# Recurrence chain: the next chunk's state-independent matmuls and transposes moved into the current chunk's steps, with new PSUM placement, double-buffered key tiles and new semaphores

A Trainium2 kernel in raw Bass, reviewed for correctness before it was run.

## The reference

~~~python
import jax, jax.numpy as jnp
from jax import lax
import numpy as np
D_MODEL = 2048
BATCH = 1
SEQ = 512
DEPTH = 1
D_MIX = D_MODEL
HEAD_DIM = 64
RWKV_WIDTH = D_MIX // 2
FOX_WIDTH = D_MIX - RWKV_WIDTH
RWKV_HEADS = RWKV_WIDTH // HEAD_DIM
FOX_HEADS = FOX_WIDTH // HEAD_DIM
DECAY_LORA = max(32, int(round(1.8 * D_MODEL ** 0.5 / 32)) * 32)
ICLR_LORA = max(32, int(round(1.8 * D_MODEL ** 0.5 / 32)) * 32)
GATE_LORA = max(32, int(round(0.6 * D_MODEL ** 0.8 / 32)) * 32)
RWKV_COLS = 3 * RWKV_WIDTH + DECAY_LORA + ICLR_LORA + GATE_LORA
FOX_COLS = 3 * FOX_WIDTH + FOX_HEADS
N_IN = RWKV_COLS + FOX_COLS
D_FF = -(-(8 * D_MODEL) // (3 * 256)) * 256
PLE_DIM = 256
BLOCK_Q = 128
RMS_EPS = 1e-6
GN_EPS = 64e-5
kernel_name = "rwkv7_fox_hybrid_layer"
def rmsnorm(x, g, eps=RMS_EPS):
    xf = x.astype(jnp.float32)
    y = xf * lax.rsqrt(jnp.mean(xf * xf, axis=-1, keepdims=True) + eps)
    return (y * g.astype(jnp.float32)).astype(x.dtype)
def token_shift(u):
    return jnp.pad(u, ((0, 0), (1, 0), (0, 0)))[:, :-1]
def rwkv7_scan(r, w, k, v, kk, a):
    b, s, h, n = r.shape
    seq_first = lambda t: jnp.swapaxes(t, 0, 1)
    def step(state, inp):
        r_t, w_t, k_t, v_t, kk_t, a_t = inp
        sa = jnp.einsum('bhvk,bhk->bhv', state, -kk_t)
        state = (state * w_t[:, :, None, :]
                 + sa[..., None] * (kk_t * a_t)[:, :, None, :]
                 + v_t[..., None] * k_t[:, :, None, :])
        y_t = jnp.einsum('bhvk,bhk->bhv', state, r_t)
        return state, y_t
    state0 = jnp.zeros((b, h, n, n), jnp.float32)
    _, y = lax.scan(step, state0, tuple(seq_first(t) for t in (r, w, k, v, kk, a)))
    return seq_first(y)
def rwkv7_mix(u, mu, w0, w2, a0, a2, g2, k_k, k_a, r_k, lnx_g, lnx_b):
    b, s, _ = u.shape
    u = (u + (token_shift(u) - u) * mu).astype(jnp.float32)
    r, k, v, xw, xa, xg = jnp.split(
        u, np.cumsum([RWKV_WIDTH, RWKV_WIDTH, RWKV_WIDTH, DECAY_LORA, ICLR_LORA]).tolist(), axis=-1)
    w_log = -jax.nn.softplus(-(w0 + jnp.tanh(xw) @ w2)) - 0.5
    decay = jnp.exp(-jnp.exp(w_log))
    a = jax.nn.sigmoid(a0 + xa @ a2)
    g = jax.nn.sigmoid(xg) @ g2
    heads = lambda t: t.reshape(b, s, RWKV_HEADS, HEAD_DIM)
    kk = heads(k * k_k)
    kk = kk / jnp.maximum(jnp.linalg.norm(kk, axis=-1, keepdims=True), 1e-12)
    k = k * (1.0 + (a - 1.0) * k_a)
    rh, kh, vh = heads(r), heads(k), heads(v)
    y = rwkv7_scan(rh, heads(decay), kh, vh, kk, heads(a))
    mean = jnp.mean(y, axis=-1, keepdims=True)
    var = jnp.mean(jnp.square(y - mean), axis=-1, keepdims=True)
    y = ((y - mean) * lax.rsqrt(var + GN_EPS)).reshape(b, s, RWKV_WIDTH) * lnx_g + lnx_b
    bonus = jnp.sum(rh * kh * r_k, axis=-1, keepdims=True) * vh
    y = (y + bonus.reshape(b, s, RWKV_WIDTH)) * g
    return y
def fox_mix(u, q_norm_g, k_norm_g, fgate_b):
    b, s, _ = u.shape
    q, k, v, f_raw = jnp.split(u, [FOX_WIDTH, 2 * FOX_WIDTH, 3 * FOX_WIDTH], axis=-1)
    heads = lambda t: t.reshape(b, s, FOX_HEADS, HEAD_DIM).astype(jnp.float32)
    q = rmsnorm(heads(q), q_norm_g)
    k = rmsnorm(heads(k), k_norm_g)
    v = heads(v)
    log_f = jax.nn.log_sigmoid(f_raw.astype(jnp.float32) + fgate_b)
    c = jnp.cumsum(log_f, axis=1).transpose(0, 2, 1)
    scale = HEAD_DIM ** -0.5
    outs = []
    for blk in range(s // BLOCK_Q):
        s0, s1 = blk * BLOCK_Q, (blk + 1) * BLOCK_Q
        scores = jnp.einsum('bqhd,bkhd->bhqk', q[:, s0:s1], k[:, :s1]) * scale
        bias = c[:, :, s0:s1, None] - c[:, :, None, :s1]
        causal = jnp.arange(s1)[None, :] <= (s0 + jnp.arange(BLOCK_Q))[:, None]
        scores = jnp.where(causal, scores + bias, -jnp.inf)
        probs = jax.nn.softmax(scores, axis=-1)
        outs.append(jnp.einsum('bhqk,bkhd->bqhd', probs, v[:, :s1]))
    return jnp.concatenate(outs, axis=1).reshape(b, s, FOX_WIDTH)
def setup_inputs(seed: int = 0) -> dict:
    key = jax.random.key(seed)
    ks = jax.random.split(key, 32)
    nrm = lambda k, shape, sc: jax.random.normal(k, shape, jnp.float32) * sc
    uni = lambda k, shape, lo, hi: jax.random.uniform(k, shape, jnp.float32, lo, hi)
    L = DEPTH
    return {
        "x": nrm(ks[0], (BATCH, SEQ, D_MODEL), 1.0),
        "p": nrm(ks[1], (DEPTH, BATCH, SEQ, PLE_DIM), 1.0),
        "attn_norm_g": 1.0 + nrm(ks[2], (L, D_MODEL), 0.02),
        "w_in": nrm(ks[3], (L, D_MODEL, N_IN), D_MODEL ** -0.5),
        "shift_mu": uni(ks[4], (L, RWKV_COLS), 0.0, 1.0),
        "w0": uni(ks[5], (L, RWKV_WIDTH), -6.0, 1.0),
        "w2": nrm(ks[6], (L, DECAY_LORA, RWKV_WIDTH), 0.5 * DECAY_LORA ** -0.5),
        "a0": nrm(ks[7], (L, RWKV_WIDTH), 0.1),
        "a2": nrm(ks[8], (L, ICLR_LORA, RWKV_WIDTH), 0.5 * ICLR_LORA ** -0.5),
        "g2": nrm(ks[9], (L, GATE_LORA, RWKV_WIDTH), GATE_LORA ** -0.5),
        "k_k": 0.85 + nrm(ks[10], (L, RWKV_WIDTH), 0.05),
        "k_a": 1.0 + nrm(ks[11], (L, RWKV_WIDTH), 0.05),
        "r_k": nrm(ks[12], (L, RWKV_HEADS, HEAD_DIM), 0.1),
        "lnx_g": 1.0 + nrm(ks[13], (L, RWKV_WIDTH), 0.02),
        "lnx_b": nrm(ks[14], (L, RWKV_WIDTH), 0.02),
        "q_norm_g": 1.0 + nrm(ks[15], (L, HEAD_DIM), 0.02),
        "k_norm_g": 1.0 + nrm(ks[16], (L, HEAD_DIM), 0.02),
        "fgate_b": uni(ks[17], (L, FOX_HEADS), 1.0, 6.0),
        "w_out": nrm(ks[18], (L, D_MIX, D_MODEL), D_MIX ** -0.5),
        "ffn_norm_g": 1.0 + nrm(ks[19], (L, D_MODEL), 0.02),
        "w_gate": nrm(ks[20], (L, D_MODEL, D_FF), D_MODEL ** -0.5),
        "w_up": nrm(ks[21], (L, D_MODEL, D_FF), D_MODEL ** -0.5),
        "w_down": nrm(ks[22], (L, D_FF, D_MODEL), D_FF ** -0.5),
        "ple_proj": nrm(ks[23], (L, PLE_DIM, D_MODEL), PLE_DIM ** -0.5),
        "ple_norm_g": 1.0 + nrm(ks[24], (L, D_MODEL), 0.02),
        "ple_gate_norm_g": 1.0 + nrm(ks[25], (L, D_MODEL), 0.02),
        "ple_gate_w": nrm(ks[26], (L, D_MODEL, D_MODEL), D_MODEL ** -0.5),
        "ple_gate_b": nrm(ks[27], (L, D_MODEL), 0.02),
    }
def reference(x, p, attn_norm_g, w_in, shift_mu, w0, w2, a0, a2, g2, k_k, k_a, r_k,
              lnx_g, lnx_b, q_norm_g, k_norm_g, fgate_b, w_out, ffn_norm_g, w_gate,
              w_up, w_down, ple_proj, ple_norm_g, ple_gate_norm_g, ple_gate_w, ple_gate_b):
    h = x
    for i in range(DEPTH):
        u = rmsnorm(h, attn_norm_g[i]) @ w_in[i]
        u_rwkv, u_fox = u[..., :RWKV_COLS], u[..., RWKV_COLS:]
        y_rwkv = rwkv7_mix(u_rwkv, shift_mu[i], w0[i], w2[i], a0[i], a2[i], g2[i],
                           k_k[i], k_a[i], r_k[i], lnx_g[i], lnx_b[i])
        y_fox = fox_mix(u_fox, q_norm_g[i], k_norm_g[i], fgate_b[i])
        y = jnp.concatenate([y_rwkv, y_fox], axis=-1).astype(h.dtype)
        h = h + y @ w_out[i]
        hn = rmsnorm(h, ffn_norm_g[i])
        h = h + (jax.nn.silu(hn @ w_gate[i]) * (hn @ w_up[i])) @ w_down[i]
        e = rmsnorm(p[i] @ ple_proj[i], ple_norm_g[i])
        gate = jax.nn.sigmoid(rmsnorm(h, ple_gate_norm_g[i]) @ ple_gate_w[i] + ple_gate_b[i])
        h = h + gate * e
    return h
_drawn_inputs = setup_inputs
def setup_inputs(seed=0):
    import zlib
    import numpy as np
    out = dict(_drawn_inputs(seed))
    spreads = {}
    factors = {'attn_norm_g': 3.745,
     'w2': 6.316,
     'a0': 3.718,
     'k_k': 24.826,
     'k_a': 2.961,
     'lnx_g': 46.332,
     'lnx_b': 49.682,
     'q_norm_g': 8.0,
     'k_norm_g': 8.0,
     'ffn_norm_g': 4.532,
     'ple_norm_g': 56.64,
     'ple_gate_norm_g': 64.0,
     'ple_gate_b': 64.0}
    for name, (base, spread) in spreads.items():
        noise = np.random.default_rng([zlib.crc32(name.encode()), seed]).standard_normal(out[name].shape)
        drawn = base * np.exp(spread * noise) if base else spread * noise
        out[name] = __import__('jax').numpy.asarray(drawn.astype(out[name].dtype))
    for name, factor in factors.items():
        out[name] = (out[name] * factor).astype(out[name].dtype)
    return out
~~~

## The kernel before

This version passed the check below.

Parts that the change does not touch are left out, as marked.

~~~python
import math
import concourse.bass as bass
from concourse import mybir
F32 = mybir.dt.float32
F32R = mybir.dt.float32r
BF16 = mybir.dt.bfloat16
U32 = mybir.dt.uint32
ALU = mybir.AluOpType
ACT = mybir.ActivationFunctionType
AX = mybir.AxisListType
P = 128
SEQ = 512
D_MODEL = 2048
KT = D_MODEL // P
HALF = KT // 2
TT = SEQ // P
HD = 64
GROUPS = 4
GH = 4
LORA = 96
LORA_SLABS = 4
GROUP_SLABS = 12
IN_SLABS = LORA_SLABS + GROUPS * GROUP_SLABS
OUT_SLABS = D_MODEL // P
D_FF = 5632
CHUNKS = 4
CF = D_FF // P // CHUNKS
DOWN_HALVES = (6, CF - 6)
N_OUT = IN_SLABS
N_FFN = N_OUT + OUT_SLABS
CHUNK_SLABS = 2 * CF + OUT_SLABS
N_PROJ = N_FFN + CHUNKS * CHUNK_SLABS
PROJ_SLABS = 2
PROJ_TILES = 8
N_GATE = N_PROJ + PROJ_SLABS
TILE_GATE = N_PROJ + PROJ_SLABS * PROJ_TILES
CH = 64
SB = 16
LEVELS = 2
NC = SEQ // CH
ROUND_AT, SUBTRACT_AT = ((0, 8), (0, 3)), ((0, 8), (2, 4))
ITEMS_START, ITEM_STEPS = 5, 5
PARTS = {"scores": 0, "exp": 1, "scale": 2, "turn": 7, "values": 9}
GRAM_SLOTS = (1, 3, 5, 7)
SOLVE_SLOT, SOLVE_RATE = 19, 2
X_SLOTS, D_SLOTS = (42, 47), (44, 49)
CHAIN_SLOT, CHAIN_STEP = 52, 5
U_AT, STATE_AT = 2, 3
NORM_X, NORM_FFN, NORM_GATE, NORM_E = 1, 2, 3, 4
DECAY = math.exp(-0.5)
RMS_EPS, GN_EPS = 1e-6, 64e-5
C_ID, C_ONE, C_BLK, C_I64, C_MASK, C_LEVEL = 0, P, 2 * P, 3 * P, 3 * P + CH, 3 * P + 3 * CH
C_I16 = C_LEVEL + 2 * LEVELS * CH
C_COL = C_I16 + SB * SB
PAR = {}
# ... lines 56 to 58 left out
N_PAR = sum(w for _, w in PAR.values())
MU_K, MU_R, MU_V, K_K, K_A, R_K, W0, A0, LN_G, LN_B = range(10)
NG_PAR = 10
# ... lines 62 to 64 left out
def layer(nc, d):
    sems = {}
    def S(name):
        if name not in sems:
            sems[name] = nc.alloc_semaphore(name)
        return sems[name]
    scratch = {}
    def own_wait(eng, place=1):
# ... lines 73 to 77 left out
        else:
            nc.scalar.activation(t[:, 1:2], t[:, 0:1], ACT.Copy)
    f32 = lambda name, shape: nc.dram_tensor(name, shape, F32)
    y_dram = f32("y_scratch", [KT, P, SEQ]).ap()
# ... lines 82 to 144 left out
    AR = sb("AR", [P, 2, 2, SEQ])
    B_t = sb("B_t", [P, 2, SEQ])
    K_t = sb("K_t", [P, 2, SEQ])
    bonus = sb("bonus", [P, 2, SEQ])
    v_st = sb("v_st", [P, NC, 2, HD])
    st_scale = sb("st_scale", [P, 2, NC])
    ln_par = sb("ln_par", [P, 2, 2])
    mid = sb("mid", [P, NC])
    q_aug = sb("q_aug", [P, GH, SEQ])
    k_aug = sb("k_aug", [P, GH, SEQ])
    fv_tok = sb("fv_tok", [P, TT, 2 * P])
    small = sb("small", [P, 64])
    o_t = sb("o_t", [P, 2, SEQ])
    overlay = at[0]
    sg_t = sb("sg_t", [P, SEQ])
    a_t = sb("a_t", [P, SEQ])
    d_t = sb("d_t", [P, SEQ])
    pi_t = sb("pi_t", [P, SEQ])
    cf = sb("cf", [P, 2, SEQ])
    at[0] = overlay
    acc_x = sb("acc_x", [P, 2, SEQ])
    at[0] = overlay
    M_t = sb("M_t", [P, 2, NC, 2, 2 * CH])
    after_keys = at[0]
    at[0] = overlay + 4 * 4 * SEQ
    probs_T = [sb("probs_T_even", [P, TT, SEQ])]
    assert at[0] == after_keys
    probs = sb("probs", [P, 2, SEQ])
    probs_T.append(sb("probs_T_odd", [P, TT, SEQ]))
    at[0] = after_keys
    VT_t = sb("VT_t", [P, 4 * NC, CH])
    V_t, T_t = VT_t[:, 0:2 * NC, :], VT_t[:, 2 * NC:4 * NC, :]
    levels_at = at[0] - 4 * 2 * NC * CH
    blocks_at = at[0]
    X_t = sb("X_t", [P, 2 * NC, CH])
    at[0] = blocks_at
    solved = sb("solved", [P, 2, SB, SB])
    block_t = sb("block_t", [P, SB, SB])
    outer_t = sb("outer_t", [P, SB * SB // 4])
    at[0] = levels_at
    state = sb("state", [P, 2, 2, HD])
    carried = sb("carried", [P, 2, HD])
    bk_tok = sb("bk_tok", [P, 2, 2, HD])
    R0_t = sb("R0_t", [P, 2, HD])
    U_t = sb("U_t", [P, 2, HD])
    psum = [nc.alloc_psum_tensor(f"bank{i}", [P, SEQ], F32) for i in range(8)]
    aux, b3, b4, b5, b6, b7 = psum[2:]
    def gain_of(name):
        a, w = PAR[name]
        return par[:, a:a + w]
    def const(c, n=P):
        return consts[:, c:c + n]
    def repeated(c, width, count):
        return consts[:, c:c + width].unsqueeze(1).to_broadcast([P, count, width])
    ident = consts[:, C_I64:C_I64 + CH]
    CB_RMS, CB_GN, CB_KK = range(3)
    cb = lambda i: ccol[:, i:i + 1]
    raw_landed = [S("raw_landed_first_half"), S("raw_landed_second_half")]
    hi_ready, lo_ready, weights_used = S("hi_ready"), S("lo_ready"), S("weights_used")
    tile_evacuated = S("tile_evacuated")
    ring_slots = lambda n_par, half: 2 * n_par + half
    def load_slab(sp, n, src, cols=(HALF * P, HALF * P), start=0):
        for half in range(2):
            after(sp, lo_ready, 2 * n + half - 1)
            sp.dma_start(raw[:, half, 0:cols[half]], src[:, sum(cols[:half]):sum(cols[:half + 1])]
                         ).then_inc(raw_landed[half], 16)
    def round_slab(act, n, par2, cols=(HALF * P, HALF * P), halves=(0, 1)):
        for half in halves:
            act.wait_ge(raw_landed[half], 16 * (n + 1))
            after(act, weights_used, 2 * n + half - 3)
            nc.scalar.activation(w_hi[:, ring_slots(par2, half), 0:cols[half]], raw[:, half, 0:cols[half]],
                                 ACT.Copy).then_inc(hi_ready, 1)
    def subtract_slab(dve, n, par2, cols=(HALF * P, HALF * P), halves=(0, 1)):
        for half in halves:
            dve.wait_ge(hi_ready, 2 * n + half + 1)
            s = ring_slots(par2, half)
            nc.vector.tensor_tensor(w_lo[:, s, 0:cols[half]], raw[:, half, 0:cols[half]],
                                    w_hi[:, s, 0:cols[half]].bitcast(F32), ALU.subtract).then_inc(lo_ready, 1)
    def three_products(out, s, col, x_hi, x_lo, start, stop, between=()):
# ... lines 224 to 229 left out
    def multiply_slab(pe, n, par2, x_hi, x_lo, kts=(HALF, HALF), side=None, input_ready=None):
        after(pe, tile_evacuated, n - 1)
        kt = 0
        for half in range(2):
# ... lines 234 to 242 left out
            last.then_inc(weights_used, 1)
    bank_b = [b3, b4, b5, b6, b7]
    s_bank = [b3, b4]
    pt_bank = [b5, b6]
    hp = lambda j: slice(HD * (j % 2), HD * (j % 2) + HD)
    tok = lambda tt: slice(tt * P, (tt + 1) * P)
    chunk = lambda c: slice(c * CH, (c + 1) * CH)
    def both_heads(out, weights, moving, start, stop, done=None, cross=False):
        for h in range(2):
            ins = nc.tensor.matmul(out[hp(h + cross)], weights[hp(h)], moving[hp(h)], start=start, stop=stop,
                                   skip_group_check=True)
            if done is not None:
# ... lines 255 to 285 left out
    def pe_values(pe, f):
# ... lines 287 to 289 left out
        for c in range(NC):
            both_heads(aux[:, chunk(c)], t2[:, chunk(c)], ident, True, True, S("v_turned") if c == NC - 1 else None)
    def pe_fox_values(pe, g, ft):
        pe.wait_ge(tile_evacuated, LORA_SLABS + GROUP_SLABS * g + GROUP_SLABS - 1 + ft)
# ... lines 294 to 296 left out
    def pe_fox_prep(pe, s, kt, g):
# ... lines 298 to 310 left out
        else:
            pe.wait_ge(S("fox_rstd_ready"), 4 * g + 4)
            pe_fox_values(pe, g, 0)
    mean_bank, var_bank, gate_bank = (b5, b6), (b7, b5), (b6, b7)
    def pe_finish(pe, s, kt, gp):
        if s != 0:
            return
        if kt in (1, 2):
            ft = kt - 1
            pe.wait_ge(S("Y_ready"), NC * gp + NC)
            nc.tensor.matmul(mean_bank[ft][:], const(C_BLK), AR[:, ft, 1, :], start=True, stop=True
                             ).then_inc(S("y_sum_done"), 1)
        if kt == 2:
# ... lines 324 to 345 left out
    def pe_attention(pe, s, kt, gp):
        q = attention_item(s, kt, "scores")
        if q is not None:
# ... lines 349 to 355 left out
            bank = s_bank[q % 2]
            nc.tensor.matmul(bank[:, 0:n], q_aug[0:HD + 2, j, tok(i)], k_aug[0:HD + 2, j, 0:n],
                             start=True, stop=False, skip_group_check=True)
            nc.tensor.matmul(bank[:, tok(i)], id16[:, 0:P], id16[:, P:2 * P],
# ... lines 360 to 374 left out
        if q is not None and q % (2 * TT) == 2 * TT - 1:
# ... lines 376 to 382 left out
            for kb in range(TT):
                for head in (j - 1, j):
                    ins = nc.tensor.matmul(b7[hp(head), kb * P:SEQ], fv_tok[:, kb, head * HD:(head + 1) * HD],
                                           probs_T[head % 2][:, kb, kb * P:SEQ], start=kb == 0, stop=kb == TT - 1,
                                           skip_group_check=True)
                    if kb == TT - 1:
                        ins.then_inc(S("pv_done"), 1)
    slot_of = lambda s, kt: KT * (s - 6) + kt
    gram_bank, level_bank, v_bank, y_bank = (b3, b4, b5, b6), (b3, b4), (b5, b6), (b4, b5)
    halves_of = [range(half * NC, (half + 1) * NC) for half in range(2)]
    all_keys = M_t[:, 0].rearrange("p c f k -> p (c f) k")[:, :, 0:CH]
    keys_of = lambda i: all_keys[:, i, :]
    column = lambda i: slice(i % NC * CH, (i % NC + 1) * CH)
    def chain_step(st):
        c, k = (st - CHAIN_SLOT) // CHAIN_STEP, (st - CHAIN_SLOT) % CHAIN_STEP
        return (c, k) if 0 <= c < NC else (None, None)
    def pe_grams(pe, st, g):
# ... lines 400 to 411 left out
        for c in (2 * p, 2 * p + 1):
            for ft in range(2):
                for n, lhs in enumerate((B_t, K_t)):
                    both_heads(gram_bank[p % 2 * 2 + n][:, tok(c % 2 * 2 + ft)], lhs[:, ft, chunk(c)],
                               AR[:, ft, :, chunk(c)], True, True, S("grams_done") if c % 2 == ft == 1 else None,
                               cross=n == 0)
    def pe_levels(pe, st, g):
        if st in X_SLOTS:
# ... lines 420 to 422 left out
            else:
                pe.wait_ge(S("T_ready"), 2 * g + 2)
            yield
            for half in range(2):
                for i in halves_of[half]:
                    both_heads(level_bank[half][:, column(i)], keys_of(i), T_t[:, i, :], True, True,
                               S("X_done") if i % NC == NC - 1 else None)
        if st in D_SLOTS:
            m = D_SLOTS.index(st)
            if m > 0:
                pe.wait_ge(S("V_ready"), 4 * g + 2)
            pe.wait_ge(S("X_ready"), 4 * g + 2 * m + 2)
            yield
            if m == 0:
                for half in range(2):
                    for i in halves_of[half]:
                        both_heads(level_bank[half][:, column(i)], V_t[:, i, :], X_t[:, i, :], True, True,
                                   S("dT_done") if i % NC == NC - 1 else None)
            for half in range(2):
                for i in halves_of[half]:
                    both_heads(v_bank[half][:, column(i)], X_t[:, i, :], V_t[:, i, :], True, True,
                               S("dV_done") if i % NC == NC - 1 else None)
    def pe_chain(pe, st, g):
        c, k = chain_step(st)
        if c is None:
            return
        b = NC * g + c
        entering = state[:, c % 2]
        if k == 0:
            if c == 0:
                pe.wait_ge(S("V_ready"), 4 * g + 4)
                pe.wait_ge(S("v_st_ready"), 2 * g + 2)
                if not (isinstance(g, int) and g == 0):
                    pe.wait_ge(S("o_ready"), 2 * g)
            else:
                pe.wait_ge(S("state_ready"), (NC - 1) * g + c)
            if c >= 2:
                pe.wait_ge(S("Y_ready"), b - 1)
            yield
            y = y_bank[c % 2]
            for ft in range(2):
                if c > 0:
                    both_heads(b3[:, chunk(ft)], AR[:, ft, 0, chunk(c)], entering[:, ft, :], ft == 0, False, cross=True)
                if c < NC - 1:
                    both_heads(b7[:, chunk(ft)], K_t[:, ft, chunk(c)], ident, True, True,
                               S("bk_turned") if ft == 1 else None)
            for ft in range(2):
                both_heads(b3[:, chunk(ft)], M_t[:, 1, c, ft, 0:CH], v_st[:, c, ft, :], c == ft == 0, True,
                           S("R0_done") if ft == 1 else None, cross=True)
                if c > 0:
                    both_heads(y[:, chunk(ft)], entering[:, ft, :], AR[:, ft, 1, chunk(c)], ft == 0, False)
            for ft in range(2):
                if c < NC - 1:
                    both_heads(b6[:, chunk(2 + ft)], B_t[:, ft, chunk(c)], ident, True, True,
                               S("bk_turned") if ft == 1 else None, cross=True)
                both_heads(y[:, chunk(ft)], v_st[:, c, ft, :], M_t[:, 1, c, ft, CH:2 * CH], c == ft == 0, False)
        if k == U_AT:
            pe.wait_ge(S("R0_ready"), b + 1)
            if c < NC - 1:
                pe.wait_ge(S("bk_tok_ready"), (NC - 1) * g + c + 1)
            yield
            for ft in range(2):
                if c < NC - 1:
                    both_heads(b6[:, chunk(ft)], bk_tok[:, 1, ft, :], v_st[:, c, ft, :], ft == 0, False)
            for ft in range(2):
                both_heads(b3[:, chunk(2 + ft)], V_t[:, 2 * c + ft, :], R0_t[:, ft, :], ft == 0, True,
                           S("U_done") if ft == 1 else None)
        if k == STATE_AT:
            pe.wait_ge(S("U_ready"), b + 1)
            yield
            for ft in range(2):
                if c < NC - 1:
                    both_heads(b6[:, chunk(ft)], bk_tok[:, 0, ft, :], U_t[:, ft, :], False, True,
                               S("state_step_done") if ft == 1 else None, cross=True)
            for ft in range(2):
                both_heads(y_bank[c % 2][:, chunk(ft)], U_t[:, ft, :], M_t[:, 0, c, ft, CH:2 * CH], False, True,
                           S("Y_done") if ft == 1 else None, cross=True)
    def pe_recurrence(pe, s, kt, g):
        yield from pe_grams(pe, slot_of(s, kt), g)
        yield from pe_levels(pe, slot_of(s, kt), g)
        yield from pe_chain(pe, slot_of(s, kt), g)
    def act_rwkv_prep(act, s, kt, g):
        ft, kind = s // 3, s % 3
        f = 2 * g + ft
        gp_col = lambda c: g_par[:, ft, c:c + 1]
        if kind == 0 and kt == 8:
            act.wait_ge(S("z_done"), f + 1)
            act.wait_ge(S("g_par_landed"), 16 * (g + 1))
            nc.scalar.activation(sg_t[:], aux[:], ACT.Sigmoid, bias=gp_col(W0)).then_inc(S("sigmoid_z_ready"), 1)
        if kind == 0 and kt == 10:
            act.wait_ge(S("a_done"), f + 1)
            nc.scalar.activation(a_t[:], aux[:], ACT.Sigmoid, bias=gp_col(A0)).then_inc(S("a_ready"), 1)
        if kind == 0 and kt == 12:
            act.wait_ge(S("d_ready"), f + 1)
            act.wait_ge(S("st_exponent_ready"), f + 1)
            act.wait_ge(S("d_prev_ready"), f + 1)
            nc.scalar.activation(pi_t[:], d_t[:], ACT.Exp, scale=DECAY).then_inc(S("inverse_decay_ready"), 1)
            act.wait_ge(S("inverse_decay_ready"), f + 1)
            nc.scalar.activation(d_t[:], d_t[:], ACT.Exp, scale=-DECAY)
            nc.scalar.activation(sg_t[:], sg_t[:], ACT.Exp, scale=-DECAY)
            nc.scalar.activation(st_scale[:, ft, 0:NC - 1], small[:, 0:NC - 1], ACT.Exp,
                                 scale=-DECAY).then_inc(S("decays_ready"), 1)
        if kind == 1 and kt == 1:
            act.wait_ge(S("k_mixed"), f + 1)
            nc.scalar.activation(t1[:], t2[:], ACT.Square, scale=gp_col(K_K)).then_inc(S("k_square_ready"), 1)
        if kind == 1 and kt == 6:
            act.wait_ge(S("k_sum_ready"), f + 1)
            nc.scalar.activation(t1[:], t1[:], ACT.Ln, scale=2.0 ** 16).then_inc(S("k_log_ready"), 1)
            act.wait_ge(S("k_log_ready"), f + 1)
            nc.scalar.activation(t1[:], t1[:], ACT.Exp, scale=-0.5, bias=cb(CB_KK)).then_inc(S("k_rnorm_ready"), 1)
        if kind == 2 and kt == 5:
            act.wait_ge(S("bonus_done"), f + 1)
            if not (isinstance(g, int) and g == 0):
                act.wait_ge(S("y_plus_bonus"), 2 * g)
            nc.scalar.activation(bonus[:, ft, :], aux[:], ACT.Copy).then_inc(S("bonus_ready"), 1)
        if s == 3 and kt == 5:
            act_values(act, g, 0)
    def act_values(act, g, ft):
        act.wait_ge(S("v_turned"), 2 * (2 * g + ft + 1))
        nc.scalar.activation(v_st[:, :, ft, :], aux[:].rearrange("p (t c) -> p t c", t=NC), ACT.Copy
                             ).then_inc(S("v_st_ready"), 1)
    def act_fox_values(act, gf, ft):
        act.wait_ge(S("fox_v_turned"), gf + 1)
        nc.scalar.activation(fv_tok[:, :, tok(ft)], aux[:].rearrange("p (t c) -> p t c", t=TT), ACT.Copy
                             ).then_inc(S("fox_v_tok_ready"), 1)
    def act_fox_prep(act, s, kt, g):
# ... lines 549 to 554 left out
        if 0 <= c < 4 and kt == 5:
            act.wait_ge(S("fox_sum_done"), 4 * g + c + 1)
            nc.scalar.activation(t2[:], aux[:], ACT.Ln, scale=1.0 / HD, bias=cb(CB_RMS)
                                 ).then_inc(S("fox_log_ready"), 1)
            act.wait_ge(S("fox_log_ready"), 4 * g + c + 1)
# ... lines 560 to 562 left out
    def act_finish(act, s, kt, gp):
# ... lines 564 to 567 left out
        if kt in (2, 3):
            ft = kt - 2
            act.wait_ge(S("y_centered"), 2 * gp + ft + 1)
            nc.scalar.activation((t1, t2)[ft][:], AR[:, ft, 1, :], ACT.Square).then_inc(S("y_squared"), 1)
        if kt == 6:
            for ft in range(2):
                act.wait_ge(S("y_var_done"), 2 * gp + ft + 1)
                nc.scalar.activation((t1, t2)[ft][:], var_bank[ft][:], ACT.Ln, scale=1.0 / HD, bias=cb(CB_GN)
                                     ).then_inc(S("y_log_ready"), 1)
            for ft in range(2):
                act.wait_ge(S("y_log_ready"), 2 * gp + ft + 1)
                nc.scalar.activation((t1, t2)[ft][:], (t1, t2)[ft][:], ACT.Exp, scale=-0.5
                                     ).then_inc(S("y_rstd_ready"), 1)
    def act_attention(act, s, kt, gp):
        q = attention_item(s, kt, "exp")
        if q is not None:
            n = (q % TT + 1) * P
            act.wait_ge(S("max_ready"), 16 * gp + q + 1)
            if q >= 2:
                act.wait_ge(S("probs_turned"), 16 * gp + q - 1)
            nc.scalar.activation(probs[:, q % 2, 0:n], s_bank[q % 2][:, 0:n], ACT.Exp,
                                 bias=small[:, 8 + q % 2:9 + q % 2], accum_out=small[:, 10 + q % 2:11 + q % 2]
                                 ).then_inc(S("probs_ready"), 1)
        q = attention_item(s, kt, "turn")
        if q is not None:
            j, i = q // TT, q % TT
            n = (i + 1) * P
            act.wait_ge(S("probs_turned"), 16 * gp + q + 1)
            if i == 0 and j == 2:
                act.wait_ge(S("pv_done"), 4 * gp + j)
            nc.scalar.activation(probs_T[j % 2][:, 0:i + 1, tok(i)],
                                 pt_bank[q % 2][:, 0:n].rearrange("p (k c) -> p k c", c=P), ACT.Copy
                                 ).then_inc(S("probs_T_ready"), 1)
    by_chunk = lambda ap: ap.rearrange("p (f c) -> p f c", c=CH)
    def act_recurrence(act, s, kt, g):
        st = slot_of(s, kt)
        c, k = chain_step(st)
        if st in X_SLOTS:
            m = X_SLOTS.index(st)
            for half in range(2):
                act.wait_ge(S("X_done"), 2 * (4 * g + 2 * m + half + 1))
                nc.scalar.activation(X_t[:, half * NC:(half + 1) * NC, :], by_chunk(level_bank[half][:]), ACT.Copy
                                     ).then_inc(S("X_ready"), 1)
        if k == 0:
            act.wait_ge(S("R0_done"), 2 * (NC * g + c + 1))
            nc.scalar.activation(R0_t[:], by_chunk(b3[:, 0:2 * CH]), ACT.Copy).then_inc(S("R0_ready"), 1)
            if c < NC - 1:
                act.wait_ge(S("bk_turned"), 4 * ((NC - 1) * g + c + 1))
                nc.scalar.activation(bk_tok[:, 1], by_chunk(b7[:, 0:2 * CH]), ACT.Copy)
                nc.scalar.activation(bk_tok[:, 0], by_chunk(b6[:, 2 * CH:4 * CH]), ACT.Copy
                                     ).then_inc(S("bk_tok_ready"), 1)
        if k == U_AT:
            act.wait_ge(S("U_done"), 2 * (NC * g + c + 1))
            nc.scalar.activation(U_t[:], by_chunk(b3[:, 2 * CH:4 * CH]), ACT.Copy).then_inc(S("U_ready"), 1)
        if k == STATE_AT:
            act.wait_ge(S("Y_done"), 2 * (NC * g + c + 1))
            nc.scalar.activation(AR[:, :, 1, chunk(c)], by_chunk(y_bank[c % 2][:, 0:2 * CH]), ACT.Copy
                                 ).then_inc(S("Y_ready"), 1)
    def evacuate(dve, n, par2):
        dve.wait_ge(weights_used, 2 * n + 2)
        return nc.vector.tensor_tensor(u_t[:, 1:SEQ + 1], psum[par2][:], rstd_x[:], ALU.mult)
    def dve_arrival_rwkv(dve, s, g):
        n = LORA_SLABS + GROUP_SLABS * g + s - 1
        ft, kind = (s - 1) // 3, (s - 1) % 3
        f = 2 * g + ft
        a = 6 * g + s - 1
        gp_col = lambda c: g_par[:, ft, c:c + 1]
        if s == 1 and isinstance(g, int) and g == 0:
            dve.wait_ge(S("lora_mixed"), LORA_SLABS - 1)
        if s == 1 and not (isinstance(g, int) and g == 0):
            dve.wait_ge(S("fox_v_turned"), 2 * g)
        evacuate(dve, n, (s - 1) % 2).then_inc(tile_evacuated, 1)
        if kind == 1:
            dve.wait_ge(S("K_ready"), f + 1)
        if kind == 2:
            dve.wait_ge(S("bonus_done"), f + 1)
        dve.wait_ge(tile_evacuated, n + 1)
        nc.vector.tensor_tensor(t1[:], u_t[:, 0:SEQ], u_t[:, 1:SEQ + 1], ALU.subtract).then_inc(S("shift_ready"), 1)
        if s == 1:
            dve.wait_ge(S("g_par_landed"), 16 * (g + 1))
        dve.wait_ge(S("shift_ready"), LORA_SLABS + a + 1)
        if kind == 0:
            if ft == 1:
                dve.wait_ge(S("v_turned"), 2 * f)
            after(dve, S("bonus_v_ready"), f)
            nc.vector.scalar_tensor_tensor(out=t2[:], in0=t1[:], scalar=gp_col(MU_K), in1=u_t[:, 1:SEQ + 1],
                                           op0=ALU.mult, op1=ALU.add).then_inc(S("k_mixed"), 1)
        if kind == 1:
            if ft == 0 and not (isinstance(g, int) and g == 0):
                dve.wait_ge(S("y_rwkv_stored"), 32 * g)
            nc.vector.scalar_tensor_tensor(out=AR[:, ft, 1, :], in0=t1[:], scalar=gp_col(MU_R),
                                           in1=u_t[:, 1:SEQ + 1], op0=ALU.mult, op1=ALU.add
                                           ).then_inc(S("r_mixed"), 1)
            dve.wait_ge(S("r_mixed"), f + 1)
            nc.vector.scalar_tensor_tensor(out=t1[:], in0=AR[:, ft, 1, :], scalar=gp_col(R_K), in1=t2[:],
                                           op0=ALU.mult, op1=ALU.mult).then_inc(S("rk_ready"), 1)
            dve.wait_ge(S("rk_ready"), f + 1)
            nc.vector.tensor_tensor(AR[:, ft, 1, :], AR[:, ft, 1, :], d_t[:], ALU.mult).then_inc(S("R_ready"), 1)
        if kind == 2:
            nc.vector.scalar_tensor_tensor(out=t2[:], in0=t1[:], scalar=gp_col(MU_V), in1=u_t[:, 1:SEQ + 1],
# ... lines 668 to 671 left out
    def dve_rwkv_prep(dve, s, kt, g):
# ... lines 673 to 675 left out
        if kind == 0 and kt == 9:
            dve.wait_ge(S("sigmoid_z_ready"), f + 1)
            after(dve, S("R_ready"), f)
            for c in range(NC):
                ins = nc.vector.tensor_tensor_scan(d_t[:, chunk(c)], ones[:, 0:CH], sg_t[:, chunk(c)], 0.0, ALU.mult,
                                                   ALU.add)
            ins.then_inc(S("scan_step"), 1)
            dve.wait_ge(S("scan_step"), 2 * f + 1)
            d3 = d_t[:].rearrange("p (t c) -> p t c", t=NC)
            nc.vector.tensor_copy(mid[:], d3[:, :, CH // 2 - 1]).then_inc(S("scan_step"), 1)
            dve.wait_ge(S("scan_step"), 2 * f + 2)
            nc.vector.tensor_tensor(d3, d3, mid[:].unsqueeze(2).to_broadcast([P, NC, CH]), ALU.subtract
                                    ).then_inc(S("d_ready"), 1)
            dve.wait_ge(S("d_ready"), f + 1)
            nc.vector.tensor_tensor(small[:, 0:NC - 1], d3[:, 0:NC - 1, CH - 1], mid[:, 1:NC], ALU.add
                                    ).then_inc(S("st_exponent_ready"), 1)
        if kind == 1 and kt == 5:
            dve.wait_ge(S("k_sum_done"), f + 1)
            nc.vector.tensor_scalar(t1[:], aux[:], 1e-24, None, ALU.max).then_inc(S("k_sum_ready"), 1)
        if kind == 1 and kt == 9:
# ... lines 696 to 699 left out
            dve.wait_ge(S("key_step"), 6 * f + 1)
            nc.vector.scalar_tensor_tensor(out=AR[:, ft, 0, :], in0=t1[:], scalar=-1.0, in1=sg_t[:],
                                           op0=ALU.mult, op1=ALU.mult).then_inc(S("key_step"), 1)
        if kind == 1 and kt == 10:
            dve.wait_ge(S("key_step"), 6 * f + 2)
            nc.vector.tensor_tensor(t1[:], t1[:], a_t[:], ALU.mult).then_inc(S("key_step"), 1)
            dve.wait_ge(S("key_step"), 6 * f + 3)
            nc.vector.tensor_tensor(B_t[:, ft, :], t1[:], pi_t[:], ALU.mult).then_inc(S("key_step"), 1)
        if kind == 1 and kt == 11:
            nc.vector.tensor_scalar(a_t[:], a_t[:], -1.0, gp_col(K_A), ALU.add, ALU.mult
# ... lines 710 to 713 left out
        if kind == 1 and kt == 12:
            dve.wait_ge(S("key_step"), 6 * f + 6)
            nc.vector.tensor_tensor(K_t[:, ft, :], t2[:], pi_t[:], ALU.mult).then_inc(S("K_ready"), 1)
    def dve_arrival_fox(dve, s, g):
        n = LORA_SLABS + GROUP_SLABS * g + s - 1
# ... lines 719 to 725 left out
    def dve_fox_prep(dve, s, kt, g):
        c = s - 7
        if 0 <= c < 4 and kt == 6:
            dve.wait_ge(S("fox_rstd_ready"), 4 * g + c + 1)
            dst, gain = (q_aug, qg8) if c < 2 else (k_aug, gain_of("k_g"))
            for hh in range(2):
                ps = slice(HD * hh, HD * hh + HD)
                ins = nc.vector.scalar_tensor_tensor(out=dst[0:HD, 2 * (c % 2) + hh, :], in0=u_t[ps, 1:SEQ + 1],
                                                     scalar=gain[ps, :], in1=t2[ps, :], op0=ALU.mult, op1=ALU.mult)
            ins.then_inc(S("fox_qk_ready"), 1)
    def dve_finish(dve, s, kt, gp):
        if s != 0:
            return
        if kt in (1, 2):
            ft = kt - 1
            dve.wait_ge(S("y_sum_done"), 2 * gp + ft + 1)
            nc.vector.scalar_tensor_tensor(out=AR[:, ft, 1, :], in0=mean_bank[ft][:], scalar=-1.0 / HD,
                                           in1=AR[:, ft, 1, :], op0=ALU.mult, op1=ALU.add
                                           ).then_inc(S("y_centered"), 1)
        if kt in (7, 10):
# ... lines 746 to 748 left out
            dve.wait_ge(S("y_rstd_ready"), f + 1)
            nc.vector.scalar_tensor_tensor(out=AR[:, ft, 1, :], in0=AR[:, ft, 1, :], scalar=ln_par[:, ft, 0:1],
                                           in1=rs[:], op0=ALU.mult, op1=ALU.mult).then_inc(S("y_normed"), 1)
            dve.wait_ge(S("y_normed"), f + 1)
            nc.vector.scalar_tensor_tensor(out=AR[:, ft, 1, :], in0=AR[:, ft, 1, :], scalar=ln_par[:, ft, 1:2],
                                           in1=bonus[:, ft, :], op0=ALU.add, op1=ALU.add
                                           ).then_inc(S("y_plus_bonus"), 1)
        if kt in (8, 11):
            ft = (kt - 8) // 3
            dve.wait_ge(S("g_done"), 2 * gp + ft + 1)
            dve.wait_ge(S("y_plus_bonus"), 2 * gp + ft + 1)
            nc.vector.tensor_tensor(AR[:, ft, 1, :], AR[:, ft, 1, :], gate_bank[ft][:], ALU.mult
                                    ).then_inc(S("y_rwkv_ready"), 1)
    def dve_attention(dve, s, kt, gp):
# ... lines 763 to 773 left out
        if q is not None and q % (2 * TT) == 2 * TT - 1:
            j = q // TT
            dve.wait_ge(S("pv_done"), 4 * gp + j + 1)
            if j == 1:
                dve.wait_ge(S("o_stored"), 32 * gp + 1)
            nc.vector.tensor_copy(o_t[:, j // 2, :], b7[:]).then_inc(S("o_ready"), 1)
    LN_SLOT = 9
    def level_mask(m, lower):
        return repeated(C_LEVEL + (2 * m + lower) * CH, CH, NC).bitcast(U32)
    def dve_recurrence(dve, s, kt, g):
        st = slot_of(s, kt)
        if st == LN_SLOT:
            nc.vector.tensor_copy(ln_par[:], g_par[:, :, LN_G:LN_B + 1]).then_inc(S("ln_kept"), 1)
        for i in range(NC):
            p, n = i // 2, i % 2
            if st == GRAM_SLOTS[p] + n:
                dve.wait_ge(S("grams_done"), 2 * (NC * g + i + 1))
                dve.wait_ge(S("M_cleared"), NC * g + NC // 2 * n + p + 1)
                own_wait(dve, 1 + i % 4)
                nc.vector.copy_predicated(M_t[:, n, 2 * p:2 * p + 2].rearrange("p c f k -> p (c f) k"),
                                          repeated(C_MASK, 2 * CH, 4).bitcast(U32),
                                          gram_bank[i % 4][:].rearrange("p (n c) -> p n c", n=4)
                                          ).then_inc(S("M_ready"), 1)
# ... lines 797 to 817 left out
        if st in D_SLOTS:
            m = D_SLOTS.index(st)
            for half in range(2):
                if m == 0:
                    dve.wait_ge(S("dT_done"), 2 * (2 * g + half + 1))
                    own_wait(dve, 1 + half)
                    nc.vector.copy_predicated(half_of(T_t, half), level_mask(m, 1), by_chunk(level_bank[half][:])
                                              ).then_inc(S("T_ready"), 1)
            for half in range(2):
# ... lines 827 to 856 left out
    def pool_clear(pool, c, g):
# ... lines 858 to 866 left out
        half, p = divmod(c, NC // 2)
        nc.gpsimd.memset(M_t[:, half, 2 * p:2 * p + 2].rearrange("p c f k -> p (c f k)"), 0.0).then_inc(S("M_cleared"), 1)
    def pool_recurrence(pool, s, kt, g):
        st = slot_of(s, kt)
        if st < NC // 2:
            pool_clear(pool, NC // 2 + st, g)
        if st in (4, 5):
            nc.gpsimd.memset((V_t, T_t)[st - 4], 0.0).then_inc(S("blocks_cleared"), 1)
        c, k = chain_step(st)
        if k == 0 and 0 < c < NC - 1:
# ... lines 877 to 964 left out
    TAIL_TILES = [*range(6), *range(8, 14), 6, 7, 14, 15]
# ... lines 966 to 979 left out
    with nc.Block() as block:
        @block.sync
        def _(sp):
# ... lines 983 to 1012 left out
            def store_rwkv(gp):
                sp.wait_ge(S("y_rwkv_ready"), 2 * gp + 2)
                for ft in range(2):
                    sp.dma_start(y_dram[2 * gp + ft], AR[:, ft, 1, :]).then_inc(S("y_rwkv_stored"), 16)
            def store_fox(gp):
                sp.wait_ge(S("o_ready"), 2 * gp + 2)
# ... lines 1019 to 1039 left out
            def group(g, gp):
                for s in range(GROUP_SLABS):
# ... lines 1042 to 1054 left out
                    if s == 6:
# ... lines 1056 to 1058 left out
                        cg = bass.ds(GH * g, GH) if gp is not None else slice(0, GH)
                        sp.dma_start(q_aug[HD + 1:HD + 2, :, :], c_dram[0:1, cg, :]).then_inc(S("c_rows_landed"), 16)
                        sp.dma_start(k_aug[HD:HD + 1, :, :], c_dram[1:2, cg, :]).then_inc(S("c_rows_landed"), 16)
                    if s == 7:
                        return_blocks(g)
# ... lines 1064 to 1205 left out
        def _(act):
# ... lines 1207 to 1248 left out
            def tail(st, s, kt):
# ... lines 1250 to 1253 left out
                if st in cut_at:
# ... lines 1255 to 1262 left out
                    if i == 0:
                        act.wait_ge(weights_used, 2 * N_OUT)
                    nc.scalar.activation(in_hi[:, k, :], tail_source(k), ACT.Copy).then_inc(S("in_hi_ready"), 1)
            tail_steps(tail)
            def out_pair(i, last):
# ... lines 1268 to 1273 left out
            def gate_up_pair(c, i, last):
                for j in range(2):
# ... lines 1276 to 1281 left out
                    else:
                        act.wait_ge(S("act_product_ready"), t + 1)
                        nc.scalar.activation(act_hi[:, i, :], up_s[:], ACT.Copy).then_inc(S("act_hi_ready"), 1)
            def down_pair(c, i, last, final):
                for j in range(2):
# ... lines 1287 to 1291 left out
            for k in range(2):
                nc.scalar.activation(p_hi[:, k, :], p_raw[:, k, :], ACT.Copy).then_inc(S("p_hi_ready"), 1)
            with act.Fori(0, CHUNKS - 1) as c:
                pairs(act, CF, lambda i, last: gate_up_pair(c, i, last))
# ... lines 1296 to 1323 left out
        def _(dve):
# ... lines 1325 to 1337 left out
            for i in range(KT // 2):
                dve.wait_ge(S("x_squared_even"), i + 1)
                after(dve, S("x_summed_dve"), i)
                nc.vector.tensor_tensor(acc_x[:, 0, :], acc_x[:, 0, :], sqx[:, 2 * (i % 2), :], ALU.add
                                        ).then_inc(S("x_summed_dve"), 1)
            nc.vector.tensor_scalar(qg8[:], gain_of("q_g"), HD ** -0.5, None, ALU.mult).then_inc(S("q_gain_ready"), 1)
            dve.wait_ge(S("ones_landed"), 32)
            dve.wait_ge(S("consts_landed"), 32)
# ... lines 1346 to 1482 left out
        def _(pool):
# ... lines 1484 to 1496 left out
            for i, t in enumerate((q_aug, k_aug)):
                after(pool, S("aug_ones_ready"), i)
                nc.gpsimd.memset(t[HD:HD + 2, :, :], 1.0).then_inc(S("aug_ones_ready"), 1)
            pool.wait_ge(S("aug_ones_ready"), 2)
            pool.wait_ge(S("consts_landed"), 32)
# ... lines 1502 to 1546 left out
def kernel(x, p, attn_norm_g, w_in, shift_mu, w0, w2, a0, a2, g2, k_k, k_a, r_k, lnx_g, lnx_b, q_norm_g,
# ... lines 1548 to 1552 left out
    A = lambda v: np.asarray(v)[0]
    wi, mu = A(w_in), A(shift_mu)
    RW = 1024
# ... lines 1556 to 1613 left out
    d = {k: nc.dram_tensor(k, v.shape, mybir.dt.from_np(v.dtype), kind="ExternalInput").ap()
         for k, v in arrays.items()}
    d["out"] = nc.dram_tensor("out", [KT, P, SEQ], F32, kind="ExternalOutput").ap()
# ... lines 1617 to 1620 left out
~~~

## The change

The chain step that receives a new state should do only the work that depends on that state. The right-hand side, the B and K transposes and the value part of Y for chunk `c + 1` are therefore issued during the `U_AT` and `STATE_AT` steps of chunk `c`, where PE would otherwise wait. The B transposes move into the upper half of `b3`, U moves to `b7` beside the K transposes, and `bk_tok` becomes double-buffered by chunk parity. `B_turned`, `K_turned`, `B_tok_ready` and `K_tok_ready` replace the two combined semaphores, and chunk 0 does its ahead work in its own first step.

~~~diff
--- before.py
+++ after.py
@@ -183,9 +183,9 @@
     outer_t = sb("outer_t", [P, SB * SB // 4])
     at[0] = levels_at
     state = sb("state", [P, 2, 2, HD])
     carried = sb("carried", [P, 2, HD])
-    bk_tok = sb("bk_tok", [P, 2, 2, HD])
+    bk_tok = sb("bk_tok", [P, 2, 2, 2, HD])
     R0_t = sb("R0_t", [P, 2, HD])
     U_t = sb("U_t", [P, 2, HD])
     psum = [nc.alloc_psum_tensor(f"bank{i}", [P, SEQ], F32) for i in range(8)]
     aux, b3, b4, b5, b6, b7 = psum[2:]
@@ -455,49 +455,69 @@
                 if not (isinstance(g, int) and g == 0):
                     pe.wait_ge(S("o_ready"), 2 * g)
             else:
                 pe.wait_ge(S("state_ready"), (NC - 1) * g + c)
-            if c >= 2:
-                pe.wait_ge(S("Y_ready"), b - 1)
+            if 0 < c < NC - 1:
+                pe.wait_ge(S("B_tok_ready"), (NC - 1) * g + c + 1)
             yield
-            y = y_bank[c % 2]
             for ft in range(2):
-                if c > 0:
-                    both_heads(b3[:, chunk(ft)], AR[:, ft, 0, chunk(c)], entering[:, ft, :], ft == 0, False, cross=True)
-                if c < NC - 1:
-                    both_heads(b7[:, chunk(ft)], K_t[:, ft, chunk(c)], ident, True, True,
-                               S("bk_turned") if ft == 1 else None)
-            for ft in range(2):
-                both_heads(b3[:, chunk(ft)], M_t[:, 1, c, ft, 0:CH], v_st[:, c, ft, :], c == ft == 0, True,
-                           S("R0_done") if ft == 1 else None, cross=True)
-                if c > 0:
-                    both_heads(y[:, chunk(ft)], entering[:, ft, :], AR[:, ft, 1, chunk(c)], ft == 0, False)
-            for ft in range(2):
-                if c < NC - 1:
-                    both_heads(b6[:, chunk(2 + ft)], B_t[:, ft, chunk(c)], ident, True, True,
-                               S("bk_turned") if ft == 1 else None, cross=True)
-                both_heads(y[:, chunk(ft)], v_st[:, c, ft, :], M_t[:, 1, c, ft, CH:2 * CH], c == ft == 0, False)
+                if c == 0:
+                    pe_ahead_B(0, ft)
+                    pe_ahead_K(0, ft)
+                else:
+                    both_heads(b3[:, chunk(ft)], AR[:, ft, 0, chunk(c)], entering[:, ft, :], False, True,
+                               S("R0_done") if ft == 1 else None, cross=True)
+                    both_heads(y_bank[c % 2][:, chunk(ft)], entering[:, ft, :], AR[:, ft, 1, chunk(c)], False, False)
         if k == U_AT:
             pe.wait_ge(S("R0_ready"), b + 1)
             if c < NC - 1:
-                pe.wait_ge(S("bk_tok_ready"), (NC - 1) * g + c + 1)
+                pe.wait_ge(S("K_tok_ready"), (NC - 1) * g + c + 1)
             yield
             for ft in range(2):
                 if c < NC - 1:
-                    both_heads(b6[:, chunk(ft)], bk_tok[:, 1, ft, :], v_st[:, c, ft, :], ft == 0, False)
+                    both_heads(b6[:, chunk(ft)], bk_tok[:, c % 2, 1, ft, :], v_st[:, c, ft, :], ft == 0, False)
+                    pe_right_side(c + 1, ft)
             for ft in range(2):
-                both_heads(b3[:, chunk(2 + ft)], V_t[:, 2 * c + ft, :], R0_t[:, ft, :], ft == 0, True,
+                both_heads(b7[:, chunk(ft)], V_t[:, 2 * c + ft, :], R0_t[:, ft, :], ft == 0, True,
                            S("U_done") if ft == 1 else None)
+                if c < NC - 2:
+                    pe_turn_B(c + 1, ft)
         if k == STATE_AT:
             pe.wait_ge(S("U_ready"), b + 1)
+            if c < NC - 1:
+                pe.wait_ge(S("B_tok_ready"), (NC - 1) * g + c + 1)
+            if c >= 1:
+                pe.wait_ge(S("Y_ready"), b)
             yield
             for ft in range(2):
                 if c < NC - 1:
-                    both_heads(b6[:, chunk(ft)], bk_tok[:, 0, ft, :], U_t[:, ft, :], False, True,
+                    both_heads(b6[:, chunk(ft)], bk_tok[:, c % 2, 0, ft, :], U_t[:, ft, :], False, True,
                                S("state_step_done") if ft == 1 else None, cross=True)
+                if c < NC - 2:
+                    pe_turn_K(c + 1, ft)
             for ft in range(2):
                 both_heads(y_bank[c % 2][:, chunk(ft)], U_t[:, ft, :], M_t[:, 0, c, ft, CH:2 * CH], False, True,
                            S("Y_done") if ft == 1 else None, cross=True)
+                if c < NC - 1:
+                    pe_y_values(c + 1, ft)
+    def pe_right_side(c, ft):
+        both_heads(b3[:, chunk(ft)], M_t[:, 1, c, ft, 0:CH], v_st[:, c, ft, :], ft == 0, c == 0,
+                   S("R0_done") if c == 0 and ft == 1 else None, cross=True)
+    def pe_turn_B(c, ft):
+        both_heads(b3[:, chunk(2 + ft)], B_t[:, ft, chunk(c)], ident, False, True, S("B_turned") if ft == 1 else None,
+                   cross=True)
+    def pe_turn_K(c, ft):
+        both_heads(b7[:, chunk(2 + ft)], K_t[:, ft, chunk(c)], ident, ft == 0, True, S("K_turned") if ft == 1 else None)
+    def pe_y_values(c, ft):
+        both_heads(y_bank[c % 2][:, chunk(ft)], v_st[:, c, ft, :], M_t[:, 1, c, ft, CH:2 * CH], ft == 0, False)
+    def pe_ahead_B(c, ft):
+        pe_right_side(c, ft)
+        if ft == 1:
+            for f in range(2):
+                pe_turn_B(c, f)
+    def pe_ahead_K(c, ft):
+        pe_turn_K(c, ft)
+        pe_y_values(c, ft)
     def pe_recurrence(pe, s, kt, g):
         yield from pe_grams(pe, slot_of(s, kt), g)
         yield from pe_levels(pe, slot_of(s, kt), g)
         yield from pe_chain(pe, slot_of(s, kt), g)
@@ -610,20 +630,30 @@
                                      ).then_inc(S("X_ready"), 1)
         if k == 0:
             act.wait_ge(S("R0_done"), 2 * (NC * g + c + 1))
             nc.scalar.activation(R0_t[:], by_chunk(b3[:, 0:2 * CH]), ACT.Copy).then_inc(S("R0_ready"), 1)
-            if c < NC - 1:
-                act.wait_ge(S("bk_turned"), 4 * ((NC - 1) * g + c + 1))
-                nc.scalar.activation(bk_tok[:, 1], by_chunk(b7[:, 0:2 * CH]), ACT.Copy)
-                nc.scalar.activation(bk_tok[:, 0], by_chunk(b6[:, 2 * CH:4 * CH]), ACT.Copy
-                                     ).then_inc(S("bk_tok_ready"), 1)
+            if c == 0:
+                act_turned_B(act, g, c)
+                act_turned_K(act, g, c)
         if k == U_AT:
             act.wait_ge(S("U_done"), 2 * (NC * g + c + 1))
-            nc.scalar.activation(U_t[:], by_chunk(b3[:, 2 * CH:4 * CH]), ACT.Copy).then_inc(S("U_ready"), 1)
+            nc.scalar.activation(U_t[:], by_chunk(b7[:, 0:2 * CH]), ACT.Copy).then_inc(S("U_ready"), 1)
+            if c < NC - 2:
+                act_turned_B(act, g, c + 1)
         if k == STATE_AT:
             act.wait_ge(S("Y_done"), 2 * (NC * g + c + 1))
             nc.scalar.activation(AR[:, :, 1, chunk(c)], by_chunk(y_bank[c % 2][:, 0:2 * CH]), ACT.Copy
                                  ).then_inc(S("Y_ready"), 1)
+            if c < NC - 2:
+                act_turned_K(act, g, c + 1)
+    def act_turned_B(act, g, c):
+        act.wait_ge(S("B_turned"), 2 * ((NC - 1) * g + c + 1))
+        nc.scalar.activation(bk_tok[:, c % 2, 0], by_chunk(b3[:, 2 * CH:4 * CH]), ACT.Copy
+                             ).then_inc(S("B_tok_ready"), 1)
+    def act_turned_K(act, g, c):
+        act.wait_ge(S("K_turned"), 2 * ((NC - 1) * g + c + 1))
+        nc.scalar.activation(bk_tok[:, c % 2, 1], by_chunk(b7[:, 2 * CH:4 * CH]), ACT.Copy
+                             ).then_inc(S("K_tok_ready"), 1)
     def evacuate(dve, n, par2):
         dve.wait_ge(weights_used, 2 * n + 2)
         return nc.vector.tensor_tensor(u_t[:, 1:SEQ + 1], psum[par2][:], rstd_x[:], ALU.mult)
     def dve_arrival_rwkv(dve, s, g):
~~~

## The check

The check is the build for the chip, then a run in the instruction-level simulator with its race detector on. The run must end, and the outputs must be finite and agree with the reference within bounds. The ways it can end:

A. it passes
B. a data race: two accesses to the same memory (SBUF, PSUM or DRAM) that nothing orders, a PSUM bank conflict among them
C. a semaphore race: a wait that different increments can meet, or an increment or clear that is not ordered with a wait and can change what the wait sees
D. deadlock or hang: instructions wait on each other for ever, whether the build finds the cycle, the simulator stops, or the run times out
E. NaN or inf turns up in an output or on the way
F. wrong values: finite, but they differ from the reference by more than the check allows
G. a read of memory that was never written or still holds another tile's data, or an access out of bounds
H. the build refuses the kernel: no space, an operand or instruction that the hardware rules do not allow, or a check of the builder such as low-precision accumulation
I. the chip stops the program with an error

## The review, before the run

**Bank b3, chunks 1 to 7.** `pe_right_side(c + 1, 0)` restarts the bank at `U_AT` of c. ACT's R0 read is closed by `R0_ready >= b + 1`. Its B read of chunk c is closed by the `B_tok_ready` wait at k == 0. For c = 0, `K_tok_ready` closes it, because ACT copies B before K. `pe_turn_B` uses start False on bits that the right side has just cleared, so it overwrites. The entering-state product at k == 0 then accumulates on the right side. `R0_done` rises only there, on the last b3 write of the step. Safe.

**Bank b3, chunk 0.** The PE order at k == 0 is:
- `pe_right_side(0, 0)`, `pe_turn_K(0, 0)`, `pe_y_values(0, 0)`
- `pe_right_side(0, 1)`, which raises `R0_done` by 2
- `pe_turn_B(0, 0)` and `pe_turn_B(0, 1)`, four more matmuls into `b3[:, chunk(2 + ft)]`

ACT waits only for `act.wait_ge(S("R0_done"), 2 * (NC * g + c + 1))` and then reads `b3[:, 0:2 * CH]`. With g = 0 the value 2 is reached before the first B transpose is issued. Nothing orders ACT's read of b3 against those four writes to b3. `B_turned` is awaited only later, in `act_turned_B`.

The columns are disjoint (0–127 against 128–255), but the bank is shared and both sides cover all four quadrants. The Trainium skill's PSUM page says a TensorE write and a ScalarE read of one bank and quadrant collide even at disjoint columns, and that semaphores must guard by bank. For chunks 1 to 6 the B transposes are issued before the matmul that raises `R0_done`, and the new `B_tok_ready` wait at k == 0 guards ACT's B read of b3 against that matmul. The old code never wrote b3 between `R0_done` and `R0_ready`. This place deserves the least trust, and it recurs in every group.

**Bank b7.** U restarts it after `K_tok_ready` of c. `pe_turn_K(c + 1)` restarts it after `U_ready`. Chunk 7 has no K transpose, and U of chunk 6 was read before it. `o_ready` still guards the first use in a group. Safe.

**Bank b6.** It now carries only the state sum. It restarts at `U_AT`, after `state_ready` was awaited at k == 0. Safe.

**Banks b4 and b5.** `pe_y_values(c + 1)` restarts the bank of Y c − 1. `Y_ready >= b` with b = 8g + c means that Y was copied. For c = 0 the bank is b5, freed by `V_ready`. The write after `Y_done` goes to the other bank. Safe.

**bk_tok.** Slot `(c + 1) % 2` was last read by PE in chunk c − 1. ACT rewrites it only after `B_turned` or `K_turned` from later PE work. Safe.

**Counts.** B and K are each turned for chunks 0 to 6, giving 14 increments per group against waits of `2 * ((NC - 1) * g + c + 1)`. The tok semaphores rise 7 per group. `R0_done` rises 2 per chunk, from the right side only when c == 0. No wait depends on PE work that is itself behind that wait, so there is no cycle.

**SBUF overlay.** The list from `levels_at` grows from 3584 to 4608 bytes per partition, while T_t holds 4096. `U_t` therefore lands on the first 512 bytes of `X_t` and `solved`. PE's last X_t read, at slot 49, precedes `U_done` at slot 54. The visible code suggests that the next group's solve follows its own grams, which PE issues after the last U_t read. `probs_T_odd` already covered all of this. It looks safe, though the solve lines are not shown.

**M_t, v_st, K_t, B_t.** These are read earlier than before, but after `V_ready` and `v_st_ready`, which cover all chunks.

**Numerics.** Only the order of adding the two R0 terms, and of the first two Y terms, changes, in fp32 accumulation. No never-written PSUM is read.

The values should come out right. The unordered bank access in chunk 0 is the failure, provided the detector works by bank.

A 0.18, B 0.73, C 0.01, D 0.02, E 0.01, F 0.02, G 0.01, H 0.01, I 0.01

Forecast: B.

## The result

The version failed with a data race.

~~~text
PsumBankConflict: PSUM bank conflict (core 0): Activation READ(bank3) and the earlier PE WRITE(bank3) both use PSUM bank 3, partitions 0-31, and nothing orders them: the earlier instruction is PE instruction #918 and engine Activation is only synchronized with PE instructions through #914. Two engines may not access one 2048-byte PSUM bank within the same 32-partition quadrant at the same time, reads included and whether or not their bytes overlap (here partitions 0-63 on PE and 0-127 on Activation): the bank is one single-ported RAM per partition and the hardware does not arbitrate. On trn2 the NEFF runs to completion and NRT reports TRAINIUM_NC_ERROR_TYPE_PSUM_COLLISION (NRT_EXEC_COMPLETED_WITH_ERR, code 1004), a colliding read can return corrupted data and a colliding Activation or DVE write is mostly dropped; measured for every pairing of a PE write, an Activation read or write and a DVE read or write in one block, clean across quadrants and across banks. Order the two with a semaphore wait, or put them on different banks. (neuron-cc's scheduler fences such pairs, in a pass concourse does not run; Tile serializes the accesses to each PSUM bank.)
Prior Instruction I-1813 :  PE Matmult out=[dt.float32@bank3_set+192:[[512, 64], [1, 64]]] in=[dt.float32@consts_79_set+70528:[[1096, 64], [1, 64]], dt.float32@B_t_94_set+66048:[[1024, 64], [1, 64]]] start_tensor_calc=False stop_tensor_calc=True tile_size=(64, 64) tile_position=(64, 0)  update:S[B_turned]++1
Current Instruction I-5555 : ACT Activation wait:S[R0_done]>=2 out=[dt.float32@R0_t_124_set:[[128, 128], [1, 128]]] in=[dt.float32@bank3_set:[[512, 128], [1, 128]], 0, 1, 0] func=ActivationFunctionType.Copy  update:S[R0_ready]++1
~~~

## The repair

A later version passed the same check. Against the failing version:

~~~diff
--- before.py
+++ after.py
@@ -624,18 +624,20 @@
         c, k = chain_step(st)
         if st in X_SLOTS:
             m = X_SLOTS.index(st)
             for half in range(2):
                 act.wait_ge(S("X_done"), 2 * (4 * g + 2 * m + half + 1))
                 nc.scalar.activation(X_t[:, half * NC:(half + 1) * NC, :], by_chunk(level_bank[half][:]), ACT.Copy
                                      ).then_inc(S("X_ready"), 1)
         if k == 0:
             act.wait_ge(S("R0_done"), 2 * (NC * g + c + 1))
+            if c == 0:
+                act.wait_ge(S("B_turned"), 2 * ((NC - 1) * g + 1))
             nc.scalar.activation(R0_t[:], by_chunk(b3[:, 0:2 * CH]), ACT.Copy).then_inc(S("R0_ready"), 1)
             if c == 0:
                 act_turned_B(act, g, c)
                 act_turned_K(act, g, c)
         if k == U_AT:
             act.wait_ge(S("U_done"), 2 * (NC * g + c + 1))
             nc.scalar.activation(U_t[:], by_chunk(b7[:, 0:2 * CH]), ACT.Copy).then_inc(S("U_ready"), 1)
             if c < NC - 2:
                 act_turned_B(act, g, c + 1)
~~~

## Why

**The fault.** In chunk 0 the value semaphore for R0 rises before PE has finished writing the bank that R0 lies in. `pe_chain` at k == 0 calls `pe_ahead_B(0, ft)` and then `pe_ahead_K(0, ft)`. With ft == 1, `pe_ahead_B` first calls `pe_right_side(c, ft)`, which carries `S("R0_done") if c == 0 and ft == 1 else None`. It then runs `pe_turn_B(c, f)` for f = 0 and 1, and `pe_turn_B` writes `b3[:, chunk(2 + ft)]`. That is the same 2 KiB bank as `b3[:, 0:2 * CH]`.

On ACT, `act.wait_ge(S("R0_done"), 2 * (NC * g + c + 1))` is the only wait on this PE work before the R0 copy. For g = 0 and c = 0 the value is 2. Both heads of `pe_right_side(0, 1)` raise the semaphore by one, so 2 is reached on the second of them.

**The numbers in the message.** `both_heads` issues two matmuls, so the two B transposes are four matmuls after that second head. The message says ACT is synchronized with PE through #914 and that the conflicting write is #918, which is four later.

The other fields agree:
- The output starts at column 192, which is `chunk(3)`, so ft == 1.
- It covers partitions 0-63 with `tile_position=(64, 0)`, which is h == 1 under `cross=True`.
- It updates `B_turned`.

So #918 is the last B-transpose matmul of chunk 0 in the first group. ACT reads columns 0-127 and the transposes write 128-255. No byte overlaps, but the bank and the quadrants are shared. The three matmuls before #918 lie equally past #914, though the message names only one.

**Why only chunk 0.** For chunks 1 to 6 the B transposes are issued at `U_AT` of the previous chunk. PE waits for `B_tok_ready` at k == 0 before the matmul that raises `R0_done`. Chunk 7 has no B transpose. Chunk 0 has no previous step and does everything in one, in an order that puts `R0_done` in the middle.

**The repair.** It adds `if c == 0:` and `act.wait_ge(S("B_turned"), 2 * ((NC - 1) * g + 1))` before the R0 copy. `B_turned` rises 2 per chunk over 7 chunks, 14 per group, so 14g + 2 is met exactly by the last B transpose of chunk 0. Matmuls finish in program order, so all four are complete by then.

What PE issues next in that step, `pe_turn_K(0, 1)` and `pe_y_values(0, 1)`, goes to b7 and b4. PE's next write to b3 is `pe_right_side(1, 0)` at `U_AT`, behind `R0_ready` and `K_tok_ready`.

The wait therefore orders the two accesses; it cures the race and does not merely quiet the check. It cannot deadlock, because PE reaches those transposes without waiting for that chunk's `R0_ready`. Of the two added lines the wait does the ordering: without the condition, later chunks would still meet the value, and the wait would add nothing there. The wait inside `act_turned_B` for chunk 0 now repeats the same value and is redundant.

**Not settled.** The run stopped at the first conflict, so later groups of the failing version were not seen, although the same code serves them. What the extra wait costs in time is not shown. Raising `R0_done` after the B transposes of chunk 0 should also order the two (not run).

## On a chip

Yes, if the two accesses overlap in time: the Trainium skill's PSUM page reports that a TensorE write and a ScalarE read of one bank and quadrant, even at disjoint columns, raise `PSUM_COLLISION` with status 1004 and that colliding reads mostly return wrong data. The tool message gives the same code and says that a colliding read can return corrupted data, but no chip run of this kernel is shown, so how often the four matmuls would meet the R0 copy is open.

## The review in hindsight

The review was right on the cause and the letter. The deciding step was listing PE's issue order inside chunk 0's k == 0 step and placing `R0_done` in it: `pe_right_side(0, 1)`, "which raises `R0_done` by 2", then "four more matmuls into `b3[:, chunk(2 + ft)]`". Setting that against ACT's single wait left the four writes unordered, and #914 against #918 in the message is that same count.

Two comparisons firmed it up. In chunks 1 to 6 the B transposes come before the matmul that raises `R0_done`, and the old code put the B transposes in `b6`, so it never wrote b3 between `R0_done` and `R0_ready`.

The last condition, "provided the detector works by bank", was met: the message says the check holds "whether or not their bytes overlap". The banks, counts and overlay it called safe fit the repaired version, which passed with only the one wait added.

## What to carry to other kernels

When matmuls are moved or a result is placed in the free half of a PSUM bank, list every write to that bank after the increment a reader waits on. A semaphore that means "these columns are done" does not free the bank: each write by another engine to the same bank and quadrant must be ordered before the read or after it. In a software-pipelined loop, check the first trip apart, since its prologue may do the ahead work in another order and may lack the wait that protects the steady trips.
